# A change to a kernel

A Trainium2 kernel in Tile. Each change is traced through the code before it is run; then its result is given, and at the end why.

## The inputs

From the reference program:

~~~python
D_MODEL = 1024
BATCH = 1
SEQ = 2048
DEPTH = 1
D_MIX = D_MODEL
HEAD_DIM = 64
N_Q_HEADS = 8
N_KV_HEADS = 2
Q_PER_KV = N_Q_HEADS // N_KV_HEADS
D_ATTN = N_Q_HEADS * HEAD_DIM
D_CONV = D_MIX - D_ATTN
CONV_WIDTH = 31
WINDOW = 128
BLOCK = 128
N_BUCKETS = 32
MAX_EXACT = N_BUCKETS // 2
MAX_DISTANCE = 128
D_FF = int(math.ceil(8 * D_MODEL / 3 / 256) * 256)
EPS = 1e-6
D_Q = N_Q_HEADS * HEAD_DIM
D_KV = N_KV_HEADS * HEAD_DIM
D_IN = D_Q + 2 * D_KV + 2 * D_CONV
kernel_name = "hymba_conformer_swa_sink_hybrid"
_drawn_inputs = setup_inputs
def setup_inputs(seed: int = 0) -> dict:
    key = jax.random.key(seed)
    ks = jax.random.split(key, 20)
    f = jnp.float32
    nrm = lambda k, shp, sc: jax.random.normal(k, shp, f) * sc
    gain = lambda k, n: 1.0 + 0.05 * jax.random.normal(k, (n,), f)
    return {
        "x": jax.random.normal(ks[0], (BATCH, SEQ, D_MODEL), f),
        "mix_pre_g": gain(ks[1], D_MODEL),
        "mix_post_g": gain(ks[2], D_MODEL),
        "ffn_pre_g": gain(ks[3], D_MODEL),
        "ffn_post_g": gain(ks[4], D_MODEL),
        "w_in": nrm(ks[5], (D_MODEL, D_IN), D_MODEL ** -0.5),
        "conv_dw": nrm(ks[6], (CONV_WIDTH, D_CONV), CONV_WIDTH ** -0.5),
        "conv_dw_b": nrm(ks[7], (D_CONV,), 0.02),
        "conv_ln_g": gain(ks[8], D_CONV),
        "conv_ln_b": nrm(ks[9], (D_CONV,), 0.02),
        "w_conv_pw": nrm(ks[10], (D_CONV, D_CONV), D_CONV ** -0.5),
        "attn_sinks": nrm(ks[11], (N_Q_HEADS,), 0.5),
        "rel_bias": nrm(ks[12], (N_BUCKETS, N_Q_HEADS), 0.5),
        "w_out": nrm(ks[13], (D_MIX, D_MODEL), D_MIX ** -0.5),
        "w_gate": nrm(ks[14], (D_MODEL, D_FF), D_MODEL ** -0.5),
        "w_up": nrm(ks[15], (D_MODEL, D_FF), D_MODEL ** -0.5),
        "w_down": nrm(ks[16], (D_FF, D_MODEL), D_FF ** -0.5),
    }
def setup_inputs(seed=0):
    import zlib
    import numpy as np
    out = dict(_drawn_inputs(seed))
    spreads = {}
    factors = {'conv_ln_b': 3.676, 'attn_sinks': 8.0}
    for name, (base, spread) in spreads.items():
        noise = np.random.default_rng([zlib.crc32(name.encode()), seed]).standard_normal(out[name].shape)
        drawn = base * np.exp(spread * noise) if base else spread * noise
        out[name] = __import__('jax').numpy.asarray(drawn.astype(out[name].dtype))
    for name, factor in factors.items():
        out[name] = (out[name] * factor).astype(out[name].dtype)
    return out
~~~

## The kernel

This version passes the check below.

~~~python
import math
from contextlib import ExitStack
import numpy as np
import concourse.bacc as bacc
import concourse.bass as bass
import concourse.tile as tile
from concourse import bass_utils, mybir
from concourse._compat import with_exitstack
from concourse.masks import make_identity
F32 = mybir.dt.float32
F32R = mybir.dt.float32r
BF16 = mybir.dt.bfloat16
I32 = mybir.dt.int32
AF = mybir.ActivationFunctionType
ALU = mybir.AluOpType
PSUM = bass.MemoryType.PSUM
DRAM = bass.MemoryType.DRAM
S = 2048
D = 1024
DFF = 2816
P = 128
T = 512
NT = S // T
KC = D // P
NF = DFF // P
TAPS = 31
HALO = TAPS - 1
EPS = 1e-6
NEG = -1e30
W3 = 3 * P
@with_exitstack
def layer_kernel(ctx, tc, x, cols, rows, sinks, relb, onehot, exch, w_in, w_pw, w_out, w_gate, w_up, w_down, out):
    nc = tc.nc
    ctx.enter_context(nc.allow_non_contiguous_dma(reason="broadcast and skewed constant loads"))
    cst = ctx.enter_context(tc.tile_pool(name="cst", bufs=1))
    sb = ctx.enter_context(tc.tile_pool(name="sb", bufs=1))
    ps = ctx.enter_context(tc.tile_pool(name="ps", bufs=1, space=PSUM))
    dr = ctx.enter_context(tc.tile_pool(name="dr", bufs=1, space=DRAM))
    uid = [0]
    lab = ["X0"]
    def nm(s):
        uid[0] += 1
        return f"{s}@{lab[0]}_{uid[0]}"
    def f4(shape=(P, D), dt=F32):
        return sb.tile(list(shape), dt, tag="f4", name=nm("f4"), bufs=10)
    def hl():
        return sb.tile([P, 2, T], F32R, tag="hl", name=nm("hl"), bufs=16)
    def mid(shape=(P, 2, T), dt=F32R):
        return sb.tile(list(shape), dt, tag="mid", name=nm("mid"), bufs=6)
    def f2(shape=(P, T), dt=F32):
        return sb.tile(list(shape), dt, tag="f2", name=nm("f2"), bufs=8)
    def sm(n, dt=F32):
        return sb.tile([P, n], dt, tag="sm", name=nm("sm"), bufs=24)
    def bank(tag, bufs):
        return ps.tile([P, T], F32, tag=tag, name=nm(tag), bufs=bufs)
    mm = lambda: bank("mm", 3)
    tr = lambda: bank("tr", 4)
    cv = lambda: bank("cv", 1)
    act = nc.scalar.activation
    stt = nc.vector.scalar_tensor_tensor
    vtt = nc.vector.tensor_tensor
    vts = nc.vector.tensor_scalar
    ptt = nc.gpsimd.tensor_tensor
    mat = nc.tensor.matmul
    def weight(src):
        raw = sb.tile([P, D], F32, tag="raw", name=nm("raw"), bufs=3)
        nc.sync.dma_start(raw, src)
        w = sb.tile([P, 2, D], F32R, tag="w", name=nm("w"), bufs=4)
        act(w[:, 0], raw, AF.Copy)
        ptt(w[:, 1], raw, w[:, 0].bitcast(F32), ALU.subtract)
        return w
    def rsqrt(ssq, n, mean_over):
        v = sm(n)
        y = sm(n)
        t = sm(n)
        vts(v, ssq, 1.0 / mean_over, EPS, ALU.mult, ALU.add)
        vts(y.bitcast(I32), v.bitcast(I32), 1, None, ALU.logical_shift_right)
        vts(y.bitcast(I32), y.bitcast(I32), -1, 0x5F3759DF, ALU.mult, ALU.add)
        for _ in range(3):
            vtt(t, y, y, ALU.mult)
            stt(t, v, -0.5, t, ALU.mult, ALU.mult)
            stt(y, t, 1.5, y, ALU.add, ALU.mult)
        return y
    def three(o, pairs):
        n = 3 * len(pairs)
        i = 0
        for (sh, sl), (mh, ml) in pairs:
            for a, b in ((sh, mh), (sh, ml), (sl, mh)):
                mat(o, a, b, start=i == 0, stop=i == n - 1)
                i += 1
    ident = cst.tile([P, P], F32, name="ident")
    make_identity(nc, ident)
    NCOL = cols.shape[1]
    colt = cst.tile([P, NCOL], F32, name="colt")
    nc.sync.dma_start(colt, cols)
    g_pre = colt[:, 0:8]
    g_ffn = colt[:, 8:16]
    dwb = colt[:, 16:20]
    ln_g = colt[:, 20:24]
    ln_b = colt[:, 24:28]
    dw = colt[:, 28 : 28 + 4 * TAPS].rearrange("p (c j) -> p c j", c=4)
    half = cst.tile([P, 4 * TAPS + 8], F32, name="half")
    dwh = half[:, : 4 * TAPS].rearrange("p (c j) -> p c j", c=4)
    vts(dwh, dw, 0.5, None, ALU.mult)
    lnh = half[:, 4 * TAPS :]
    vts(lnh, colt[:, 20:28], 0.5, None, ALU.mult)
    snk = cst.tile([P, 8], F32, name="snk")
    nc.sync.dma_start(snk, sinks.partition_broadcast(P))
    nsnk = cst.tile([P, 8], F32, name="nsnk")
    vts(nsnk, snk, -1.0, None, ALU.mult)
    mixT = dr.tile([KC, P, S], F32, name="mixT")
    h_scr = dr.tile([S, D], F32, name="h_scr")
    flip = f2((P, P))
    nc.sync.dma_start(flip, exch)
    rel = cst.tile([33, 8], F32, name="rel")
    nc.vector.memset(rel, 1.0)
    nc.sync.dma_start(rel[0:32], relb)
    oh = f2((P, W3))
    nc.sync.dma_start(oh[0:33], onehot)
    pb = tr()
    mat(pb[0:8, 0:W3], rel, oh[0:33], start=True, stop=True)
    bs = f2((P, W3))
    nc.vector.tensor_copy(bs[0:8], pb[0:8, 0:W3])
    b_scr = dr.tile([8, W3], F32, name="b_scr")
    nc.sync.dma_start(b_scr, bs[0:8])
    bias = []
    for g in range(2):
        t = mid((P, 4, 256), F32)
        rev = f4()
        src = b_scr[4 * g : 4 * g + 4]
        nc.sync.dma_start(
            rev.rearrange("p (h k) -> p h k", h=4),
            bass.AP(tensor=src.tensor, offset=src.offset, ap=[[1, P], [W3, 4], [1, 256]]),
        )
        for n in range(2):
            o = tr()
            mat(o, flip, rev[:, n * T : (n + 1) * T], start=True, stop=True)
            nc.vector.tensor_copy(t.rearrange("p h k -> p (h k)")[:, n * T : (n + 1) * T], o)
        bias.append(t)
    kz = []
    for g in range(2):
        o = 64 * (1 - g)
        row = []
        for _ in range(2):
            k = mid((P, T + P), F32R)
            nc.gpsimd.memset(k[o : o + 64].bitcast(F32), 0.0)
            nc.gpsimd.memset(k[64 * g : 64 * g + 64, 0:P].bitcast(F32), 0.0)
            row.append(k)
        kz.append(row)
    vtok = cst.tile([P, 5, P], F32, name="vtok")
    glu_scr = dr.tile([4, P, S], F32, name="glu_scr")
    hn_scr = dr.tile([S, D], F32, name="hn_scr")
    qs = {}
    def transpose_split(xs, g):
        hn = []
        for k in range(KC):
            b = tr()
            for s in range(4):
                nc.tensor.transpose(b[:, s * P : (s + 1) * P], xs(s, k), ident)
            hk = hl()
            act(hk[:, 0], b, AF.Copy, scale=g[:, k : k + 1])
            stt(hk[:, 1], b, g[:, k : k + 1], hk[:, 0].bitcast(F32), ALU.mult, ALU.subtract)
            hn.append(hk)
        return hn
    def stage_a(t, before_kv):
        L = f"A{t}"
        lab[0] = L
        xs = []
        ssq = sm(4)
        for s in range(4):
            xt = f4()
            r0 = t * T + s * P
            nc.sync.dma_start(xt, x[r0 : r0 + P])
            j = f2((P, D), BF16)
            act(j, xt, AF.Square, accum_out=ssq[:, s : s + 1])
            xs.append(xt)
        r = rsqrt(ssq, 4, D)
        for s in range(4):
            act(xs[s], xs[s], AF.Copy, scale=r[:, s : s + 1])
        hn = transpose_split(lambda s, k: xs[s][:, k * P : (k + 1) * P], g_pre)
        yield 3.5
        lab[0] = L
        def proj(u):
            w = weight(w_in[u]).rearrange("p a (k c) -> p a k c", c=P)
            o = mm()
            three(o, [((w[:, 0, k], w[:, 1, k]), (hn[k][:, 0], hn[k][:, 1])) for k in range(KC)])
            return o
        for c in range(4):
            og = proj(2 * c)
            th = f2()
            act(th, og, AF.Tanh, scale=0.5)
            yield 5.2
            lab[0] = L
            oa = proj(2 * c + 1)
            g = f2()
            stt(g, th, 1.0, oa, ALU.add, ALU.mult)
            nc.sync.dma_start(glu_scr[c, :, t * T : (t + 1) * T], g)
            yield 5.2
            lab[0] = L
        before_kv()
        lab[0] = L
        ok = proj(8)
        for g in range(2):
            sl = slice(64 * g, 64 * g + 64)
            kh, kl = kz[g]
            if t:
                act(kh[sl, 0:P], kh[sl, T : T + P].bitcast(F32), AF.Copy)
                act(kl[sl, 0:P], kl[sl, T : T + P].bitcast(F32), AF.Copy)
            act(kh[sl, P:], ok[sl], AF.Copy)
            vtt(kl[sl, P:], ok[sl], kh[sl, P:].bitcast(F32), ALU.subtract)
        yield 5.2
        lab[0] = L
        ov = proj(9)
        vt = f2()
        act(vt, ov, AF.Copy)
        pv = tr()
        for s in range(4):
            nc.tensor.transpose(pv[:, s * P : (s + 1) * P], vt[:, s * P : (s + 1) * P], ident)
        if t:
            nc.vector.tensor_copy(vtok[:, 0], vtok[:, 4])
        nc.vector.tensor_copy(vtok[:, 1:5].rearrange("p a b -> p (a b)"), pv)
        yield 5.6
        lab[0] = L
        q = []
        for i in range(4):
            oq = proj(10 + i)
            qi = hl()
            act(qi[:, 0], oq, AF.Copy, scale=0.125)
            stt(qi[:, 1], oq, 0.125, qi[:, 0].bitcast(F32), ALU.mult, ALU.subtract)
            q.append(qi)
            yield 5.2
            lab[0] = L
        qs[t] = q
    def stage_b(t):
        L = f"B{t}"
        q = qs[t]
        for b in range(4):
            lab[0] = L
            first = t == 0 and b == 0
            lo = P if first else 0
            tok = slice(b * P, (b + 1) * P)
            win = slice(b * P, b * P + 256)
            mx = sm(8)
            pr = [f4((P, 4, 256)) for _ in range(2)]
            for i in range(4):
                o = tr().rearrange("p (g k) -> p g k", g=2)
                for g in range(2):
                    kh, kl = kz[g]
                    three(o[:, g], [((q[i][:, 0, tok], q[i][:, 1, tok]), (kh[:, win], kl[:, win]))])
                for g in range(2):
                    nc.vector.tensor_tensor_reduce(
                        out=pr[g][:, i, lo:],
                        in0=o[:, g, lo:],
                        in1=bias[g][:, i, lo:],
                        op0=ALU.add,
                        op1=ALU.max,
                        scale=1.0,
                        scalar=NEG,
                        accum_out=mx[:, 4 * g + i : 4 * g + i + 1],
                    )
                yield 0.65
                lab[0] = L
            negm = sm(8)
            stt(negm, mx, -1.0, nsnk, ALU.mult, ALU.min)
            es = sm(8)
            vtt(es, negm, snk, ALU.add)
            act(es, es, AF.Exp)
            den = sm(8)
            for g in range(2):
                for i in range(4):
                    h = 4 * g + i
                    act(
                        pr[g][:, i, lo:],
                        pr[g][:, i, lo:],
                        AF.Exp,
                        bias=negm[:, h : h + 1],
                        accum_out=den[:, h : h + 1],
                    )
            vtt(den, den, es, ALU.add)
            rd = sm(8)
            nc.vector.reciprocal(rd, den)
            yield 0.65
            pt = []
            for g in range(2):
                lab[0] = L
                ptt(
                    pr[g][:, :, lo:],
                    pr[g][:, :, lo:],
                    rd[:, 4 * g : 4 * g + 4].unsqueeze(2).to_broadcast([P, 4, 256 - lo]),
                    ALU.mult,
                )
                pg = f4((P, 2, T))
                for kb in range(1 if first else 0, 2):
                    o = tr()
                    for i in range(4):
                        nc.tensor.transpose(o[:, i * P : (i + 1) * P], pr[g][:, i, kb * P : (kb + 1) * P], ident)
                    act(pg[:, kb], o, AF.Copy)
                pt.append(pg)
                yield 0.9
            lab[0] = L
            o = tr()
            for kb in range(1 if first else 0, 2):
                for g in range(2):
                    sl = slice(64 * g, 64 * g + 64)
                    mat(o[sl], vtok[:, b + kb, sl], pt[g][:, kb], start=first or kb == 0, stop=kb == 1)
            at = f2()
            act(at, o, AF.Copy)
            c0 = t * T + b * P
            nc.sync.dma_start(
                mixT[0:4, :, c0 : c0 + P].rearrange("c p t -> p c t"), at.rearrange("p (c t) -> p c t", c=4)
            )
            yield 1.8
    def stage_c(t):
        L = f"C{t}"
        yt = sb.tile([P, 4, 4 * P], F32, tag="yt", name=f"yt@{L}", bufs=1)
        for c in range(4):
            lab[0] = L
            g = sb.tile([P, HALO + T], F32, tag="glu", name=nm("glu"), bufs=2)
            if t == 0:
                nc.vector.memset(g[:, 0:HALO], 0.0)
                nc.sync.dma_start(g[:, HALO:], glu_scr[c, :, 0:T])
            else:
                nc.sync.dma_start(g, glu_scr[c, :, t * T - HALO : (t + 1) * T])
            y = cv()
            vts(y, g[:, 0:T], dwh[:, c, 0:1], dwb[:, c : c + 1], ALU.mult, ALU.add)
            for j in range(1, TAPS):
                stt(y, g[:, j : j + T], dwh[:, c, j : j + 1], y, ALU.mult, ALU.add)
                yield 0.68
                lab[0] = L
            yc = f2()
            act(yc, y, AF.Copy)
            yield 0.68
            lab[0] = L
            b = tr()
            for s in range(4):
                nc.tensor.transpose(b[:, s * P : (s + 1) * P], yc[:, s * P : (s + 1) * P], ident)
            act(yt[:, :, c * P : (c + 1) * P], b.rearrange("p (s c) -> p s c", c=P), AF.Copy)
            yield 0.1
        lab[0] = L
        mv = sm(8).rearrange("p (s a) -> p s a", a=2)
        for s in range(4):
            st = sm(6)
            nc.vector.bn_stats(st, yt[:, s])
            nc.vector.bn_aggr(mv[:, s], st)
        r = rsqrt(mv[:, :, 1], 4, 1.0)
        nmr = sm(4)
        stt(nmr, mv[:, :, 0], -1.0, r, ALU.mult, ALU.mult)
        yield 4
        lab[0] = L
        for s in range(4):
            act(yt[:, s], yt[:, s], AF.Identity, scale=r[:, s : s + 1], bias=nmr[:, s : s + 1])
        sc = []
        for c in range(4):
            b = tr()
            for s in range(4):
                nc.tensor.transpose(b[:, s * P : (s + 1) * P], yt[:, s, c * P : (c + 1) * P], ident)
            th = f2()
            act(th, b, AF.Tanh, scale=lnh[:, c : c + 1], bias=lnh[:, 4 + c : 5 + c])
            v = f2()
            act(v, b, AF.Identity, scale=ln_g[:, c : c + 1], bias=ln_b[:, c : c + 1])
            stt(v, th, 1.0, v, ALU.add, ALU.mult)
            h = hl()
            act(h[:, 0], v, AF.Copy)
            ptt(h[:, 1], v, h[:, 0].bitcast(F32), ALU.subtract)
            sc.append(h)
            yield 2
            lab[0] = L
        for mp in range(2):
            w = weight(w_pw[mp]).rearrange("p a (m k c) -> p a m k c", m=2, c=P)
            for m in range(2):
                o = mm()
                three(o, [((w[:, 0, m, k], w[:, 1, m, k]), (sc[k][:, 0], sc[k][:, 1])) for k in range(4)])
                z = f2()
                act(z, o, AF.Copy, scale=0.5)
                nc.sync.dma_start(mixT[4 + 2 * mp + m, :, t * T : (t + 1) * T], z)
                yield 2
                lab[0] = L
    def ss(s):
        return slice((s % 4) * P, (s % 4 + 1) * P)
    def block_matmul(acc, units, ng, L):
        for s in range(len(acc)):
            for n in range(2):
                lab[0] = L
                o = tr()
                cs = slice(n * T, (n + 1) * T)
                three(o, [((a[s // 4][:, 0, ss(s)], a[s // 4][:, 1, ss(s)]), (w[:, 0, cs], w[:, 1, cs])) for a, w in units])
                if ng == 0:
                    nc.vector.tensor_copy(acc[s][:, cs], o)
                else:
                    vtt(acc[s][:, cs], acc[s][:, cs], o, ALU.add)
                yield 0.65 * len(units)
    def post_scale(acc, g_row):
        n = len(acc)
        ssq = sm(n)
        for s in range(n):
            j = f2((P, D), BF16)
            act(j, acc[s], AF.Square, accum_out=ssq[:, s : s + 1])
        r = rsqrt(ssq, n, D)
        gb = f4()
        nc.sync.dma_start(gb, rows[g_row].partition_broadcast(P))
        for s in range(n):
            stt(acc[s], acc[s], r[:, s : s + 1], gb, ALU.mult, ALU.mult)
    def stage_w(w, spill, G):
        L = f"W{w}"
        lab[0] = L
        acc = [f4() for _ in range(4)]
        for gi in range(KC // G):
            units = []
            for c in range(G * gi, G * gi + G):
                lab[0] = L
                m = f2()
                nc.sync.dma_start(m, mixT[c, :, w * T : (w + 1) * T])
                a = hl()
                act(a[:, 0], m, AF.Copy)
                vtt(a[:, 1], m, a[:, 0].bitcast(F32), ALU.subtract)
                units.append(([a], weight(w_out[c])))
            yield from block_matmul(acc, units, gi, L)
        lab[0] = L
        post_scale(acc, 0)
        ssq = sm(4)
        hs = []
        for s in range(4):
            xt = f4()
            r0 = w * T + s * P
            nc.sync.dma_start(xt, x[r0 : r0 + P])
            ptt(acc[s], xt, acc[s], ALU.add)
            nc.sync.dma_start(h_scr[r0 : r0 + P], acc[s])
            j = f2((P, D), BF16)
            act(j, acc[s], AF.Square, accum_out=ssq[:, s : s + 1])
        r = rsqrt(ssq, 4, D)
        for s in range(4):
            act(acc[s], acc[s], AF.Copy, scale=r[:, s : s + 1])
            if spill:
                r0 = w * T + s * P
                nc.sync.dma_start(hn_scr[r0 : r0 + P], acc[s])
        yield 0.1
        hns[w] = acc
    def load_hn(w):
        lab[0] = f"W{w}"
        parts = {}
        def get(s, k):
            n = k // 4
            if (s, n) not in parts:
                parts[s, n] = xt = f2()
                r0 = w * T + s * P
                nc.sync.dma_start(xt, hn_scr[r0 : r0 + P, n * T : (n + 1) * T])
            return parts[s, n][:, (k % 4) * P : (k % 4 + 1) * P]
        return get
    hns = {}
    def stage_f(ws, make_hn, finish=None):
        L = f"F{ws[0]}"
        lab[0] = L
        nsub = 4 * len(ws)
        acc = []
        hn_t = []
        mids = {}
        def gate_up(f):
            lab[0] = L
            wg = weight(w_gate[f]).rearrange("p a (k c) -> p a k c", c=P)
            wu = weight(w_up[f]).rearrange("p a (k c) -> p a k c", c=P)
            sgs = []
            for hi in range(len(ws)):
                if len(hn_t) <= hi:
                    hn_t.append(make_hn[hi]())
                lab[0] = L
                hn = hn_t[hi]
                o = mm()
                three(o, [((wg[:, 0, k], wg[:, 1, k]), (hn[k][:, 0], hn[k][:, 1])) for k in range(KC)])
                sg = f2()
                act(sg, o, AF.Silu)
                sgs.append(sg)
                yield 5.2
            ms = []
            for hn, sg in zip(hn_t, sgs):
                lab[0] = L
                o = mm()
                three(o, [((wu[:, 0, k], wu[:, 1, k]), (hn[k][:, 0], hn[k][:, 1])) for k in range(KC)])
                vtt(sg, sg, o, ALU.mult)
                m = mid()
                act(m[:, 0], sg, AF.Copy)
                ptt(m[:, 1], sg, m[:, 0].bitcast(F32), ALU.subtract)
                ms.append(m)
                yield 5.2
            mids[f] = ms
        for f in range(NF + 1):
            if f < NF:
                yield from gate_up(f)
            elif finish:
                finish()
            if f % 2 == 0 and f:
                lab[0] = L
                wd = [weight(w_down[j]) for j in (f - 2, f - 1)]
                if f == 2:
                    acc += [f4() for _ in range(nsub)]
                yield from block_matmul(acc, [(mids[j], w) for j, w in zip((f - 2, f - 1), wd)], f // 2 - 1, L)
        for hi, w in enumerate(ws):
            lab[0] = L
            a = acc[4 * hi : 4 * hi + 4]
            post_scale(a, 1)
            for s in range(4):
                ht = f4()
                r0 = w * T + s * P
                nc.sync.dma_start(ht, h_scr[r0 : r0 + P])
                vtt(ht, ht, a[s], ALU.add)
                nc.sync.dma_start(out[r0 : r0 + P], ht)
    class Lane:
        def __init__(self, rate):
            self.rate = rate
            self.items = []
            self.credit = 0.0
            self.done = set()
        def add(self, name, gen, needs=None):
            self.items.append((name, gen, needs))
        def pump(self, dt):
            self.credit = min(self.credit + dt * self.rate, 6.0)
            while self.items and self.credit > 0:
                name, gen, needs = self.items[0]
                if needs and not needs():
                    self.credit = 0.0
                    return
                try:
                    self.credit -= next(gen)
                except StopIteration:
                    self.done.add(name)
                    self.items.pop(0)
        def until(self, name):
            while name not in self.done:
                assert self.items, name
                n, gen, needs = self.items[0]
                assert not needs or needs(), n
                for _ in gen:
                    pass
                self.done.add(n)
                self.items.pop(0)
    lb = Lane(0.65)
    lc = Lane(0.8)
    lw = Lane(0.5)
    lanes = [lb, lc, lw]
    def run(gen):
        for c in gen:
            for lane in lanes:
                lane.pump(c)
    for t in range(NT):
        run(stage_a(t, (lambda: lb.until(f"B{t-1}")) if t else (lambda: None)))
        lb.add(f"B{t}", stage_b(t))
        lc.add(f"C{t}", stage_c(t))
    lc.until("C0")
    run(stage_w(0, False, 2))
    lb.until("B3")
    for w in range(1, NT):
        lw.add(f"W{w}", stage_w(w, True, 1), lambda w=w: f"C{w}" in lc.done)
    def make(w, loaded):
        def go():
            if w not in hns or loaded:
                lw.until(f"W{w}")
            return transpose_split(load_hn(w) if loaded else (lambda s, k: hns[w][s][:, k * P : (k + 1) * P]), g_ffn)
        return go
    def fin0():
        lc.until("C3")
        lw.until("W3")
    pre = {}
    def fin1():
        pre[3] = make(3, True)()
    run(stage_f([0], [make(0, False)], fin0))
    run(stage_f([1, 2], [make(1, True), make(2, True)], fin1))
    run(stage_f([3], [lambda: pre[3]]))
def _bucket_onehot():
    d = np.arange(P)
    df = np.maximum(d, 1).astype(np.float32)
    large = 16 + (np.log(df / np.float32(16)) / np.float32(math.log(8)) * np.float32(16)).astype(np.int32)
    bucket = np.where(d < 16, d, np.minimum(large, 31))
    oh = np.zeros((33, W3), np.float32)
    oh[32] = NEG
    j = 255 - d
    oh[bucket, j] = 1.0
    oh[32, j] = 0.0
    return oh
def kernel(x, mix_pre_g, mix_post_g, ffn_pre_g, ffn_post_g, w_in, conv_dw, conv_dw_b,
           conv_ln_g, conv_ln_b, w_conv_pw, attn_sinks, rel_bias, w_out,
           w_gate, w_up, w_down):
    f = lambda a: np.asarray(a)
    cc = np.ascontiguousarray
    col = lambda a, n: f(a).reshape(n, P).T
    cols = cc(np.concatenate([
        col(mix_pre_g, 8), col(ffn_pre_g, 8), col(conv_dw_b, 4), col(conv_ln_g, 4), col(conv_ln_b, 4),
        f(conv_dw).reshape(TAPS, 4, P).transpose(2, 1, 0).reshape(P, 4 * TAPS)], axis=1))
    rows = cc(np.stack([f(mix_post_g), f(ffn_post_g)]))
    ar = np.arange(P)
    units = []
    for c in range(4):
        units += [1280 + P * c + ar, 768 + P * c + ar]
    units += [512 + ar, 640 + ar]
    pair = lambda i: np.concatenate([64 * i + np.arange(64), 64 * (4 + i) + np.arange(64)])
    units += [pair(i) for i in range(4)]
    wi = f(w_in)[:, np.concatenate(units)]
    def kblocks(w):
        n = w.shape[1] // P
        return cc(w.reshape(-1, P, n, P).transpose(2, 1, 0, 3).reshape(n, P, -1))
    wo = f(w_out)[np.concatenate([pair(i) for i in range(4)] + [np.arange(512, 1024)])]
    wp = kblocks(f(w_conv_pw)).reshape(2, 2, P, 512).transpose(0, 2, 1, 3).reshape(2, P, D)
    args = [
        ("x", cc(f(x).reshape(S, D))),
        ("cols", cols),
        ("rows", rows),
        ("sinks", cc(f(attn_sinks))),
        ("relb", cc(f(rel_bias))),
        ("onehot", _bucket_onehot()),
        ("exch", cc(np.eye(P, dtype=np.float32)[::-1])),
        ("w_in", kblocks(wi)),
        ("w_pw", cc(wp)),
        ("w_out", cc(wo.reshape(KC, P, D))),
        ("w_gate", kblocks(f(w_gate))),
        ("w_up", kblocks(f(w_up))),
        ("w_down", cc(f(w_down).reshape(NF, P, D))),
    ]
    nc = bacc.Bacc("TRN2", target_bir_lowering=False, num_devices=1)
    aps = [nc.dram_tensor(n, a.shape, F32, kind="ExternalInput").ap() for n, a in args]
    out = nc.dram_tensor("out", (S, D), F32, kind="ExternalOutput").ap()
    with tile.TileContext(nc) as tc:
        layer_kernel(tc, *aps, out)
    nc.finalize()
    res = bass_utils.run_bass_kernel_spmd(nc, [dict(args)], core_ids=[0])
    return res.results[0]["out"].reshape(1, S, D)
~~~

## The check

Each version is built for the chip and then run in the instruction-level simulator with its race detector on. The run must end, and the outputs must be finite and agree with the reference within bounds. A version can fail by a data race, a semaphore race, a deadlock, NaN or inf, wrong values, a read of memory that it has not written, or a refusal by the build. The simulator fills memory that was never written with NaN and refuses most reads of bytes that still belong to an earlier tile. Tile gives a tile its slot at its first write; tiles of one tag take their slots in the order in which the code first writes them, while other ready work may be reordered; a deadlock over slots is found when the kernel is built.

## Change 1, to the kernel above

~~~diff
--- before.py
+++ after.py
@@ -41,20 +41,22 @@
     def nm(s):
         uid[0] += 1
         return f"{s}@{lab[0]}_{uid[0]}"
-    def f4(shape=(P, D), dt=F32):
-        return sb.tile(list(shape), dt, tag="f4", name=nm("f4"), bufs=10)
-    def hl():
-        return sb.tile([P, 2, T], F32R, tag="hl", name=nm("hl"), bufs=16)
-    def mid(shape=(P, 2, T), dt=F32R):
-        return sb.tile(list(shape), dt, tag="mid", name=nm("mid"), bufs=6)
-    def f2(shape=(P, T), dt=F32):
-        return sb.tile(list(shape), dt, tag="f2", name=nm("f2"), bufs=8)
+    BUFS = dict(x=4, p=4, wx=1, gb=2, hl=8, ql=4, chl=5, mid=6, fa=3, at=2, fc=3, glu=2, yt=1, raw=2, w=6)
+    def t_(tag, shape, dt=F32):
+        return sb.tile(list(shape), dt, tag=tag, name=nm(tag), bufs=BUFS[tag])
+    def f4(tag, shape=(P, D)):
+        return t_(tag, shape)
+    def f2(tag, shape=(P, T)):
+        return t_(tag, shape)
+    def hl(tag):
+        return t_(tag, (P, 2, T), F32R)
     def sm(n, dt=F32):
-        return sb.tile([P, n], dt, tag="sm", name=nm("sm"), bufs=24)
+        return sb.tile([P, n], dt, tag="sm" + lab[0][0], name=nm("sm"), bufs=12)
     def bank(tag, bufs):
         return ps.tile([P, T], F32, tag=tag, name=nm(tag), bufs=bufs)
-    mm = lambda: bank("mm", 3)
-    tr = lambda: bank("tr", 4)
+    mm = lambda: bank("mm", 4)
+    tr = lambda: bank("tr", 2)
+    ct = lambda: bank("ct", 1)
     cv = lambda: bank("cv", 1)
     act = nc.scalar.activation
     stt = nc.vector.scalar_tensor_tensor
@@ -62,13 +64,18 @@
     vts = nc.vector.tensor_scalar
     ptt = nc.gpsimd.tensor_tensor
     mat = nc.tensor.matmul
-    def weight(src):
-        raw = sb.tile([P, D], F32, tag="raw", name=nm("raw"), bufs=3)
-        nc.sync.dma_start(raw, src)
-        w = sb.tile([P, 2, D], F32R, tag="w", name=nm("w"), bufs=4)
+    def split_w(raw, tag):
+        w = hl(tag)
         act(w[:, 0], raw, AF.Copy)
         ptt(w[:, 1], raw, w[:, 0].bitcast(F32), ALU.subtract)
         return w
+    def weight(src):
+        raw = t_("raw", (P, 2, T))
+        nc.sync.dma_start(raw, src)
+        return [split_w(raw[:, n], "w") for n in range(2)]
+    def kweight(src):
+        hs = weight(src.rearrange("p (a b) -> p a b", a=2))
+        return [(hs[k // 4][:, 0, (k % 4) * P : (k % 4 + 1) * P], hs[k // 4][:, 1, (k % 4) * P : (k % 4 + 1) * P]) for k in range(KC)]
     def rsqrt(ssq, n, mean_over):
         v = sm(n)
         y = sm(n)
@@ -110,23 +117,23 @@
     vts(nsnk, snk, -1.0, None, ALU.mult)
     mixT = dr.tile([KC, P, S], F32, name="mixT")
     h_scr = dr.tile([S, D], F32, name="h_scr")
-    flip = f2((P, P))
+    flip = f2("fa", (P, P))
     nc.sync.dma_start(flip, exch)
     rel = cst.tile([33, 8], F32, name="rel")
     nc.vector.memset(rel, 1.0)
     nc.sync.dma_start(rel[0:32], relb)
-    oh = f2((P, W3))
+    oh = f2("fa", (P, W3))
     nc.sync.dma_start(oh[0:33], onehot)
     pb = tr()
     mat(pb[0:8, 0:W3], rel, oh[0:33], start=True, stop=True)
-    bs = f2((P, W3))
+    bs = f2("fa", (P, W3))
     nc.vector.tensor_copy(bs[0:8], pb[0:8, 0:W3])
     b_scr = dr.tile([8, W3], F32, name="b_scr")
     nc.sync.dma_start(b_scr, bs[0:8])
     bias = []
     for g in range(2):
-        t = mid((P, 4, 256), F32)
-        rev = f4()
+        t = t_("mid", (P, 4, 256))
+        rev = f4("x")
         src = b_scr[4 * g : 4 * g + 4]
         nc.sync.dma_start(
             rev.rearrange("p (h k) -> p h k", h=4),
@@ -137,27 +144,21 @@
             mat(o, flip, rev[:, n * T : (n + 1) * T], start=True, stop=True)
             nc.vector.tensor_copy(t.rearrange("p h k -> p (h k)")[:, n * T : (n + 1) * T], o)
         bias.append(t)
-    kz = []
-    for g in range(2):
-        o = 64 * (1 - g)
-        row = []
-        for _ in range(2):
-            k = mid((P, T + P), F32R)
-            nc.gpsimd.memset(k[o : o + 64].bitcast(F32), 0.0)
-            nc.gpsimd.memset(k[64 * g : 64 * g + 64, 0:P].bitcast(F32), 0.0)
-            row.append(k)
-        kz.append(row)
+    kz = cst.tile([P, 2, P + T], F32R, name="kz")
+    nc.gpsimd.memset(kz[:, :, 0:P].bitcast(F32), 0.0)
+    junk = cst.tile([P, D], BF16, name="junk")
     vtok = cst.tile([P, 5, P], F32, name="vtok")
     glu_scr = dr.tile([4, P, S], F32, name="glu_scr")
     hn_scr = dr.tile([S, D], F32, name="hn_scr")
     qs = {}
-    def transpose_split(xs, g):
+    def transpose_split(xs, g, tags):
         hn = []
         for k in range(KC):
-            b = tr()
+            tag = tags[k]
+            b = mm()
             for s in range(4):
                 nc.tensor.transpose(b[:, s * P : (s + 1) * P], xs(s, k), ident)
-            hk = hl()
+            hk = hl(tag)
             act(hk[:, 0], b, AF.Copy, scale=g[:, k : k + 1])
             stt(hk[:, 1], b, g[:, k : k + 1], hk[:, 0].bitcast(F32), ALU.mult, ALU.subtract)
             hn.append(hk)
@@ -168,31 +169,30 @@
         xs = []
         ssq = sm(4)
         for s in range(4):
-            xt = f4()
+            xt = f4("x")
             r0 = t * T + s * P
             nc.sync.dma_start(xt, x[r0 : r0 + P])
-            j = f2((P, D), BF16)
-            act(j, xt, AF.Square, accum_out=ssq[:, s : s + 1])
+            act(junk, xt, AF.Square, accum_out=ssq[:, s : s + 1])
             xs.append(xt)
         r = rsqrt(ssq, 4, D)
         for s in range(4):
             act(xs[s], xs[s], AF.Copy, scale=r[:, s : s + 1])
-        hn = transpose_split(lambda s, k: xs[s][:, k * P : (k + 1) * P], g_pre)
+        hn = transpose_split(lambda s, k: xs[s][:, k * P : (k + 1) * P], g_pre, ["hl"] * 8)
         yield 3.5
         lab[0] = L
         def proj(u):
-            w = weight(w_in[u]).rearrange("p a (k c) -> p a k c", c=P)
+            w = kweight(w_in[u])
             o = mm()
-            three(o, [((w[:, 0, k], w[:, 1, k]), (hn[k][:, 0], hn[k][:, 1])) for k in range(KC)])
+            three(o, [(w[k], (hn[k][:, 0], hn[k][:, 1])) for k in range(KC)])
             return o
         for c in range(4):
             og = proj(2 * c)
-            th = f2()
+            th = f2("fa")
             act(th, og, AF.Tanh, scale=0.5)
             yield 5.2
             lab[0] = L
             oa = proj(2 * c + 1)
-            g = f2()
+            g = f2("fa")
             stt(g, th, 1.0, oa, ALU.add, ALU.mult)
             nc.sync.dma_start(glu_scr[c, :, t * T : (t + 1) * T], g)
             yield 5.2
@@ -200,20 +200,16 @@
         before_kv()
         lab[0] = L
         ok = proj(8)
-        for g in range(2):
-            sl = slice(64 * g, 64 * g + 64)
-            kh, kl = kz[g]
-            if t:
-                act(kh[sl, 0:P], kh[sl, T : T + P].bitcast(F32), AF.Copy)
-                act(kl[sl, 0:P], kl[sl, T : T + P].bitcast(F32), AF.Copy)
-            act(kh[sl, P:], ok[sl], AF.Copy)
-            vtt(kl[sl, P:], ok[sl], kh[sl, P:].bitcast(F32), ALU.subtract)
+        if t:
+            act(kz[:, :, 0:P], kz[:, :, T : T + P].bitcast(F32), AF.Copy)
+        act(kz[:, 0, P:], ok, AF.Copy)
+        vtt(kz[:, 1, P:], ok, kz[:, 0, P:].bitcast(F32), ALU.subtract)
         yield 5.2
         lab[0] = L
         ov = proj(9)
-        vt = f2()
+        vt = f2("fa")
         act(vt, ov, AF.Copy)
-        pv = tr()
+        pv = mm()
         for s in range(4):
             nc.tensor.transpose(pv[:, s * P : (s + 1) * P], vt[:, s * P : (s + 1) * P], ident)
         if t:
@@ -224,7 +220,7 @@
         q = []
         for i in range(4):
             oq = proj(10 + i)
-            qi = hl()
+            qi = hl("ql")
             act(qi[:, 0], oq, AF.Copy, scale=0.125)
             stt(qi[:, 1], oq, 0.125, qi[:, 0].bitcast(F32), ALU.mult, ALU.subtract)
             q.append(qi)
@@ -241,24 +237,29 @@
             tok = slice(b * P, (b + 1) * P)
             win = slice(b * P, b * P + 256)
             mx = sm(8)
-            pr = [f4((P, 4, 256)) for _ in range(2)]
-            for i in range(4):
-                o = tr().rearrange("p (g k) -> p g k", g=2)
+            pr = [f4("p", (P, 4, 256)) for _ in range(2)]
+            for ip in range(2):
+                os = [tr().rearrange("p (j k) -> p j k", j=2) for _ in range(2)]
+                for j in range(2):
+                    i = 2 * ip + j
+                    for n, (a, k) in enumerate(((0, 0), (0, 1), (1, 0))):
+                        for g in range(2):
+                            sl = slice(64 * g, 64 * g + 64)
+                            mat(os[g][:, j], q[i][sl, a, tok], kz[sl, k, win], start=n == 0, stop=n == 2)
                 for g in range(2):
-                    kh, kl = kz[g]
-                    three(o[:, g], [((q[i][:, 0, tok], q[i][:, 1, tok]), (kh[:, win], kl[:, win]))])
-                for g in range(2):
-                    nc.vector.tensor_tensor_reduce(
-                        out=pr[g][:, i, lo:],
-                        in0=o[:, g, lo:],
-                        in1=bias[g][:, i, lo:],
-                        op0=ALU.add,
-                        op1=ALU.max,
-                        scale=1.0,
-                        scalar=NEG,
-                        accum_out=mx[:, 4 * g + i : 4 * g + i + 1],
-                    )
-                yield 0.65
+                    for j in range(2):
+                        i = 2 * ip + j
+                        nc.vector.tensor_tensor_reduce(
+                            out=pr[g][:, i, lo:],
+                            in0=os[g][:, j, lo:],
+                            in1=bias[g][:, i, lo:],
+                            op0=ALU.add,
+                            op1=ALU.max,
+                            scale=1.0,
+                            scalar=NEG,
+                            accum_out=mx[:, 4 * g + i : 4 * g + i + 1],
+                        )
+                yield 1.3
                 lab[0] = L
             negm = sm(8)
             stt(negm, mx, -1.0, nsnk, ALU.mult, ALU.min)
@@ -283,13 +284,10 @@
             pt = []
             for g in range(2):
                 lab[0] = L
-                ptt(
-                    pr[g][:, :, lo:],
-                    pr[g][:, :, lo:],
-                    rd[:, 4 * g : 4 * g + 4].unsqueeze(2).to_broadcast([P, 4, 256 - lo]),
-                    ALU.mult,
-                )
-                pg = f4((P, 2, T))
+                for i in range(4):
+                    h = 4 * g + i
+                    vts(pr[g][:, i, lo:], pr[g][:, i, lo:], rd[:, h : h + 1], None, ALU.mult)
+                pg = f4("p", (P, 2, T))
                 for kb in range(1 if first else 0, 2):
                     o = tr()
                     for i in range(4):
@@ -303,7 +301,7 @@
                 for g in range(2):
                     sl = slice(64 * g, 64 * g + 64)
                     mat(o[sl], vtok[:, b + kb, sl], pt[g][:, kb], start=first or kb == 0, stop=kb == 1)
-            at = f2()
+            at = f2("at")
             act(at, o, AF.Copy)
             c0 = t * T + b * P
             nc.sync.dma_start(
@@ -312,10 +310,11 @@
             yield 1.8
     def stage_c(t):
         L = f"C{t}"
-        yt = sb.tile([P, 4, 4 * P], F32, tag="yt", name=f"yt@{L}", bufs=1)
+        lab[0] = L
+        yt = t_("yt", (P, 4, 4 * P))
         for c in range(4):
             lab[0] = L
-            g = sb.tile([P, HALO + T], F32, tag="glu", name=nm("glu"), bufs=2)
+            g = t_("glu", (P, HALO + T))
             if t == 0:
                 nc.vector.memset(g[:, 0:HALO], 0.0)
                 nc.sync.dma_start(g[:, HALO:], glu_scr[c, :, 0:T])
@@ -327,11 +326,11 @@
                 stt(y, g[:, j : j + T], dwh[:, c, j : j + 1], y, ALU.mult, ALU.add)
                 yield 0.68
                 lab[0] = L
-            yc = f2()
+            yc = f2("fc")
             act(yc, y, AF.Copy)
             yield 0.68
             lab[0] = L
-            b = tr()
+            b = ct()
             for s in range(4):
                 nc.tensor.transpose(b[:, s * P : (s + 1) * P], yc[:, s * P : (s + 1) * P], ident)
             act(yt[:, :, c * P : (c + 1) * P], b.rearrange("p (s c) -> p s c", c=P), AF.Copy)
@@ -351,85 +350,96 @@
             act(yt[:, s], yt[:, s], AF.Identity, scale=r[:, s : s + 1], bias=nmr[:, s : s + 1])
         sc = []
         for c in range(4):
-            b = tr()
+            b = ct()
             for s in range(4):
                 nc.tensor.transpose(b[:, s * P : (s + 1) * P], yt[:, s, c * P : (c + 1) * P], ident)
-            th = f2()
+            th = f2("fc")
             act(th, b, AF.Tanh, scale=lnh[:, c : c + 1], bias=lnh[:, 4 + c : 5 + c])
-            v = f2()
+            v = f2("fc")
             act(v, b, AF.Identity, scale=ln_g[:, c : c + 1], bias=ln_b[:, c : c + 1])
             stt(v, th, 1.0, v, ALU.add, ALU.mult)
-            h = hl()
+            h = hl("chl")
             act(h[:, 0], v, AF.Copy)
             ptt(h[:, 1], v, h[:, 0].bitcast(F32), ALU.subtract)
             sc.append(h)
             yield 2
             lab[0] = L
-        for mp in range(2):
-            w = weight(w_pw[mp]).rearrange("p a (m k c) -> p a m k c", m=2, c=P)
-            for m in range(2):
-                o = mm()
-                three(o, [((w[:, 0, m, k], w[:, 1, m, k]), (sc[k][:, 0], sc[k][:, 1])) for k in range(4)])
-                z = f2()
-                act(z, o, AF.Copy, scale=0.5)
-                nc.sync.dma_start(mixT[4 + 2 * mp + m, :, t * T : (t + 1) * T], z)
-                yield 2
-                lab[0] = L
+        for m in range(4):
+            raw = f2("fc")
+            nc.sync.dma_start(raw, w_pw[m])
+            w = split_w(raw, "chl").rearrange("p a (k c) -> p a k c", c=P)
+            o = ct()
+            three(o, [((w[:, 0, k], w[:, 1, k]), (sc[k][:, 0], sc[k][:, 1])) for k in range(4)])
+            z = f2("fc")
+            act(z, o, AF.Copy, scale=0.5)
+            nc.sync.dma_start(mixT[4 + m, :, t * T : (t + 1) * T], z)
+            yield 2
+            lab[0] = L
     def ss(s):
         return slice((s % 4) * P, (s % 4 + 1) * P)
-    def block_matmul(acc, units, ng, L):
+    def block_half(acc, units, n, first, L, bank_of):
+        cs = slice(n * T, (n + 1) * T)
         for s in range(len(acc)):
+            lab[0] = L
+            o = bank_of()
+            three(o, [((a[s // 4][:, 0, ss(s)], a[s // 4][:, 1, ss(s)]), (w[:, 0], w[:, 1])) for a, w in units])
+            if first:
+                nc.vector.tensor_copy(acc[s][:, cs], o)
+            else:
+                vtt(acc[s][:, cs], acc[s][:, cs], o, ALU.add)
+            yield 0.65 * len(units)
+    def load_gb(row):
+        gb = []
+        for n in range(2):
+            t = f2("gb")
+            nc.sync.dma_start(t, rows[row, n * T : (n + 1) * T].partition_broadcast(P))
+            gb.append(t)
+        return gb
+    def post_scale(acc, gb, r):
+        for n in range(2):
+            cs = slice(n * T, (n + 1) * T)
+            stt(acc[:, cs], acc[:, cs], r, gb[n], ALU.mult, ALU.mult)
+    def stage_w(w, spill, G, atag, htag, mtag, bank_of):
+        L = f"W{w}"
+        lab[0] = L
+        acc = [f4(atag) for _ in range(4)]
+        for gi in range(KC // G):
+            lab[0] = L
+            aa = []
+            for c in range(G * gi, G * gi + G):
+                m = f2(mtag)
+                nc.sync.dma_start(m, mixT[c, :, w * T : (w + 1) * T])
+                a = hl(htag)
+                act(a[:, 0], m, AF.Copy)
+                vtt(a[:, 1], m, a[:, 0].bitcast(F32), ALU.subtract)
+                aa.append([a])
+            if G == 1:
+                wh = [[x] for x in weight(w_out[gi].rearrange("p (a b) -> p a b", a=2))]
             for n in range(2):
                 lab[0] = L
-                o = tr()
-                cs = slice(n * T, (n + 1) * T)
-                three(o, [((a[s // 4][:, 0, ss(s)], a[s // 4][:, 1, ss(s)]), (w[:, 0, cs], w[:, 1, cs])) for a, w in units])
-                if ng == 0:
-                    nc.vector.tensor_copy(acc[s][:, cs], o)
-                else:
-                    vtt(acc[s][:, cs], acc[s][:, cs], o, ALU.add)
-                yield 0.65 * len(units)
-    def post_scale(acc, g_row):
-        n = len(acc)
-        ssq = sm(n)
-        for s in range(n):
-            j = f2((P, D), BF16)
-            act(j, acc[s], AF.Square, accum_out=ssq[:, s : s + 1])
-        r = rsqrt(ssq, n, D)
-        gb = f4()
-        nc.sync.dma_start(gb, rows[g_row].partition_broadcast(P))
-        for s in range(n):
-            stt(acc[s], acc[s], r[:, s : s + 1], gb, ALU.mult, ALU.mult)
-    def stage_w(w, spill, G):
-        L = f"W{w}"
-        lab[0] = L
-        acc = [f4() for _ in range(4)]
-        for gi in range(KC // G):
-            units = []
-            for c in range(G * gi, G * gi + G):
-                lab[0] = L
-                m = f2()
-                nc.sync.dma_start(m, mixT[c, :, w * T : (w + 1) * T])
-                a = hl()
-                act(a[:, 0], m, AF.Copy)
-                vtt(a[:, 1], m, a[:, 0].bitcast(F32), ALU.subtract)
-                units.append(([a], weight(w_out[c])))
-            yield from block_matmul(acc, units, gi, L)
-        lab[0] = L
-        post_scale(acc, 0)
+                ws = wh[n] if G == 1 else weight(w_out[2 * gi : 2 * gi + 2, :, n * T : (n + 1) * T].rearrange("c p t -> p c t"))
+                yield from block_half(acc, list(zip(aa, ws)), n, gi == 0, L, bank_of)
+        lab[0] = L
+        gb = load_gb(0)
         ssq = sm(4)
-        hs = []
-        for s in range(4):
-            xt = f4()
+        for s in range(4):
+            act(junk, acc[s], AF.Square, accum_out=ssq[:, s : s + 1])
+        r = rsqrt(ssq, 4, D)
+        ssq2 = sm(4)
+        for s in range(4):
+            lab[0] = L
+            post_scale(acc[s], gb, r[:, s : s + 1])
+            xt = f4("wx")
             r0 = w * T + s * P
             nc.sync.dma_start(xt, x[r0 : r0 + P])
             ptt(acc[s], xt, acc[s], ALU.add)
             nc.sync.dma_start(h_scr[r0 : r0 + P], acc[s])
-            j = f2((P, D), BF16)
-            act(j, acc[s], AF.Square, accum_out=ssq[:, s : s + 1])
-        r = rsqrt(ssq, 4, D)
-        for s in range(4):
-            act(acc[s], acc[s], AF.Copy, scale=r[:, s : s + 1])
+            act(junk, acc[s], AF.Square, accum_out=ssq2[:, s : s + 1])
+            yield 0.1
+        lab[0] = L
+        r2 = rsqrt(ssq2, 4, D)
+        for s in range(4):
+            act(acc[s], acc[s], AF.Copy, scale=r2[:, s : s + 1])
             if spill:
                 r0 = w * T + s * P
                 nc.sync.dma_start(hn_scr[r0 : r0 + P], acc[s])
@@ -441,7 +451,7 @@
         def get(s, k):
             n = k // 4
             if (s, n) not in parts:
-                parts[s, n] = xt = f2()
+                parts[s, n] = xt = f2("fc" if (s % 2) else "at")
                 r0 = w * T + s * P
                 nc.sync.dma_start(xt, hn_scr[r0 : r0 + P, n * T : (n + 1) * T])
             return parts[s, n][:, (k % 4) * P : (k % 4 + 1) * P]
@@ -456,8 +466,8 @@
         mids = {}
         def gate_up(f):
             lab[0] = L
-            wg = weight(w_gate[f]).rearrange("p a (k c) -> p a k c", c=P)
-            wu = weight(w_up[f]).rearrange("p a (k c) -> p a k c", c=P)
+            wg = kweight(w_gate[f])
+            wu = kweight(w_up[f])
             sgs = []
             for hi in range(len(ws)):
                 if len(hn_t) <= hi:
@@ -465,8 +475,8 @@
                 lab[0] = L
                 hn = hn_t[hi]
                 o = mm()
-                three(o, [((wg[:, 0, k], wg[:, 1, k]), (hn[k][:, 0], hn[k][:, 1])) for k in range(KC)])
-                sg = f2()
+                three(o, [(wg[k], (hn[k][:, 0], hn[k][:, 1])) for k in range(KC)])
+                sg = f2("fa")
                 act(sg, o, AF.Silu)
                 sgs.append(sg)
                 yield 5.2
@@ -474,9 +484,9 @@
             for hn, sg in zip(hn_t, sgs):
                 lab[0] = L
                 o = mm()
-                three(o, [((wu[:, 0, k], wu[:, 1, k]), (hn[k][:, 0], hn[k][:, 1])) for k in range(KC)])
+                three(o, [(wu[k], (hn[k][:, 0], hn[k][:, 1])) for k in range(KC)])
                 vtt(sg, sg, o, ALU.mult)
-                m = mid()
+                m = hl("mid")
                 act(m[:, 0], sg, AF.Copy)
                 ptt(m[:, 1], sg, m[:, 0].bitcast(F32), ALU.subtract)
                 ms.append(m)
@@ -489,22 +499,29 @@
                 finish()
             if f % 2 == 0 and f:
                 lab[0] = L
-                wd = [weight(w_down[j]) for j in (f - 2, f - 1)]
                 if f == 2:
-                    acc += [f4() for _ in range(nsub)]
-                yield from block_matmul(acc, [(mids[j], w) for j, w in zip((f - 2, f - 1), wd)], f // 2 - 1, L)
+                    acc += [f4("x" if s < 4 else "p") for s in range(nsub)]
+                for n in range(2):
+                    lab[0] = L
+                    wd = weight(w_down[f - 2 : f, :, n * T : (n + 1) * T].rearrange("c p t -> p c t"))
+                    yield from block_half(acc, [(mids[j], w) for j, w in zip((f - 2, f - 1), wd)], n, f == 2, L, tr)
+        lab[0] = L
+        gb = load_gb(1)
         for hi, w in enumerate(ws):
-            lab[0] = L
-            a = acc[4 * hi : 4 * hi + 4]
-            post_scale(a, 1)
             for s in range(4):
-                ht = f4()
+                a = acc[4 * hi + s]
+                ssq = sm(1)
+                act(junk, a, AF.Square, accum_out=ssq)
+                r = rsqrt(ssq, 1, D)
+                post_scale(a, gb, r)
+                ht = f4("wx")
                 r0 = w * T + s * P
                 nc.sync.dma_start(ht, h_scr[r0 : r0 + P])
-                vtt(ht, ht, a[s], ALU.add)
-                nc.sync.dma_start(out[r0 : r0 + P], ht)
+                vtt(a, ht, a, ALU.add)
+                nc.sync.dma_start(out[r0 : r0 + P], a)
     class Lane:
-        def __init__(self, rate):
+        def __init__(self, rate, lag):
+            self.lag = lag
             self.rate = rate
             self.items = []
             self.credit = 0.0
@@ -519,7 +536,10 @@
                     self.credit = 0.0
                     return
                 try:
+                    p0 = tc.cur_priority
+                    tc.cur_priority = p0 + self.lag
                     self.credit -= next(gen)
+                    tc.cur_priority = p0
                 except StopIteration:
                     self.done.add(name)
                     self.items.pop(0)
@@ -532,9 +552,9 @@
                     pass
                 self.done.add(n)
                 self.items.pop(0)
-    lb = Lane(0.65)
-    lc = Lane(0.8)
-    lw = Lane(0.5)
+    lb = Lane(0.65, 0)
+    lc = Lane(0.8, 300)
+    lw = Lane(0.5, 0)
     lanes = [lb, lc, lw]
     def run(gen):
         for c in gen:
@@ -545,24 +565,26 @@
         lb.add(f"B{t}", stage_b(t))
         lc.add(f"C{t}", stage_c(t))
     lc.until("C0")
-    run(stage_w(0, False, 2))
+    run(stage_w(0, False, 2, "x", "hl", "fa", mm))
     lb.until("B3")
     for w in range(1, NT):
-        lw.add(f"W{w}", stage_w(w, True, 1), lambda w=w: f"C{w}" in lc.done)
+        lw.add(f"W{w}", stage_w(w, True, 1, "p", "ql", "at", tr), lambda w=w: f"C{w}" in lc.done)
+    TG = {0: ["hl"] * 8, 1: ["hl"] * 8, 2: ["ql"] * 4 + ["chl"] * 4, 3: ["hl"] * 8}
     def make(w, loaded):
         def go():
             if w not in hns or loaded:
                 lw.until(f"W{w}")
-            return transpose_split(load_hn(w) if loaded else (lambda s, k: hns[w][s][:, k * P : (k + 1) * P]), g_ffn)
+            return transpose_split(load_hn(w) if loaded else (lambda s, k: hns[w][s][:, k * P : (k + 1) * P]), g_ffn, TG[w])
         return go
     def fin0():
         lc.until("C3")
         lw.until("W3")
+        pre[1] = make(1, True)()
     pre = {}
     def fin1():
         pre[3] = make(3, True)()
     run(stage_f([0], [make(0, False)], fin0))
-    run(stage_f([1, 2], [make(1, True), make(2, True)], fin1))
+    run(stage_f([1, 2], [lambda: pre[1], make(2, True)], fin1))
     run(stage_f([3], [lambda: pre[3]]))
 def _bucket_onehot():
     d = np.arange(P)
@@ -597,7 +619,7 @@
         n = w.shape[1] // P
         return cc(w.reshape(-1, P, n, P).transpose(2, 1, 0, 3).reshape(n, P, -1))
     wo = f(w_out)[np.concatenate([pair(i) for i in range(4)] + [np.arange(512, 1024)])]
-    wp = kblocks(f(w_conv_pw)).reshape(2, 2, P, 512).transpose(0, 2, 1, 3).reshape(2, P, D)
+    wp = kblocks(f(w_conv_pw))
     args = [
         ("x", cc(f(x).reshape(S, D))),
         ("cols", cols),
~~~

### Trace

1. Hunks in order.
- Pools: per-use SBUF tags with `BUFS`; `sm` tag per stage letter, 12 slots; PSUM mm 4, tr 2, ct 1, cv 1.
- `weight` returns two `hl("w")` halves; `kweight` slices them.
- Setup tiles go to `fa`, `mid`, `x`.
- `kz` becomes one cst tile [P,2,640]; `junk` is added; `transpose_split` takes tags and uses `mm`.
- stage_a: tags `x`, `hl`, `fa`, `ql`; one K write.
- stage_b: 64-row score matmuls into two `tr` banks; `vts` scaling; tags `p`, `at`.
- stage_c: `ct`, `fc`, `chl`; four pointwise units.
- `block_half`, `load_gb`, `post_scale`, stage_w with tag arguments.
- `load_hn`: `fc` for odd s, `at` for even s.
- stage_f: halves of `w_down`; `acc` on `x` and `p`; `wx`.
- Lane priority lag; `TG`; `pre[1]` in `fin0`; host `wp` unpaired.

2. PSUM: 4+2+1+1 = 8 banks, equal to the 8 that the Trainium skill's "PSUM — Partial Sum Buffer" gives. It fits.

3. SBUF, bytes per partition. 4096-byte tags: x4+p4+wx1+hl8+ql4+chl5+mid6+raw2+w6 = 40 slots = 163840. 2048-byte tags: gb2+fa3+at2+fc3 = 10 slots = 20480. glu 542×4 = 2168, padded to 2176, ×2 = 4352. yt 8192. Constants: ident 512, colt 608, half 528, snk, nsnk, rel 96, kz 5120, junk 2048, vtok 2560, about 11490. `sm` tags A, B, C, W, F: 5×12×32 = 1920. Total about 210270. The Trainium skill's "SBUF — State Buffer" gives about 208 KiB usable, 212992. The margin is about 2.7 KiB if small tiles pad to 32 bytes; the padding code is not printed.

4. Scores. Do interleaved accumulation groups share a bank? `os[0]` and `os[1]` are two live tiles, so two banks, one per row tile (rows 0–63 for g=0, 64–127 for g=1). In one bank, j=0 runs n=0,1,2 to its end before j=1's `start=n == 0`. That start clears bits but keeps data, so j=0's sum in columns 0–255 survives. Both operands start on the same partition through `sl`. The products (0,0), (0,1), (1,0) match `three`. `kz[:, :, 0:P]` is memset before B0 reads `win` 0:256. The halo copy reads columns 512–640, written in the previous trip, after `before_kv()` has traced B{t-1}. Closed.

5. Stage_b slots. `pr` takes 2 `p` slots and `pg` takes 2 more: 4 of 4. The `tr` ring of 2 is freed by `tensor_tensor_reduce` or `act`, which need `p`, `at` or `smB`. `smB`: mx, negm, es, den, rd are 5 of 12.

6. Weights. `kweight`: half k//4, columns (k%4)×128, equals old column k×128 for k=0, 3, 4, 7. `w_pw[m]` is [128, 512] laid out (k c), matching the rearrange. `chl`: four `sc` plus one `w` is 5 of 5. `fc` in the pointwise loop: raw is freed after the split, z after its DMA. `w_out` with G=2 gives one tile per chunk c for column half n, zipped with `aa` in order. With G=1, `wh[n]` holds half n. In gate_up, wg and wu hold 4 of 6 `w` slots; a W lane holds 2 more and finishes its group before asking again.

7. `x` in F0. W0's `acc` holds all 4 `x` slots until `transpose_split` reads them at f=0. F0's `acc` is first written at f=2 and waits only on those transposes. `mid`: the bias tiles free after B3, traced by `lb.until("B3")` before F0. `load_hn`: s=0,2 on `at` (2 of 2), s=1,3 on `fc`; the n=1 loads wait for the k=3 transposes, which precede k=4 on TensorE. Closed.

8. `pre[1]` in `fin0`, at f=22 of F0. It writes 8 `hl` tiles while `hn_t[0]` holds 8 of 8. The last reader of `hn_t[0]` is gate_up(21), traced earlier. The new tiles wait on earlier work only. `pre[3]` in `fin1` replaces `pre[1]` the same way.

9. `make(2, True)` in F1, gate_up(0), hi=1. `ql` was last used by W3's `a`, `chl` by C3; both were finished in `fin0`. Four of each fit. `mid` in F1: mids[0] and mids[1] are 4 tiles, gate_up(2) adds 2, so 6 of 6 before the down matmul at f=2. At f=3 and f=4 the new tiles take the slots of mids[0] and mids[1], whose readers were traced at f=2. `fa`: two `sgs` of 3. `acc` on `p` follows W3's spill.

10. W lanes on `p`. W1 starts only after `lb.until("B3")`, so no B tile competes. W2's `acc` waits for W1's `hn_scr` stores, traced before W2 begins. `wx` has one slot; each `xt` is freed by its `ptt`. F's `ht` is freed by its `vtt`. W shares `tr` with F0's `block_half`; each bank is written and evacuated before the `yield`.

11. `gb`, 2 slots, holding both halves. W's `gb` is live across the `yield 0.1` steps. F0's `load_gb(1)` comes after `fin0` has completed W3, so no two owners interleave. W0 runs in the main generator while the W lane is empty.

12. `sm` rings. stage_f tail: each s takes ssq, v, y, t, all dead within the trip. stage_w: ssq, 3, ssq2, 3 is 8 of 12. stage_c: mv, four st, three, nmr is 9 of 12. After W's inner `yield 0.1` the loop resets `lab[0] = L`. After `before_kv()` it is reset too. `load_gb` uses a fixed tag.

13. `junk` is only written, always by ScalarE, with repeated writes tracked as dependencies. No reader exists, so nothing unwritten is read. `vts` with `rd[:, h : h + 1]` is an SBUF pointer scalar on partition 0, legal on VectorE; at `first` columns 128–256 are the ones written.

14. Priority. `tc.cur_priority = p0` is skipped on `StopIteration`, so later instructions carry 300 more after each C stage ends in `pump`. Priorities then only rise along trace order after that point. C work is delayed relative to later-traced work. C owns `ct`, `cv`, `fc`, `chl`, `glu`, `yt`, `smC` alone while it runs, so delayed C work blocks no foreign slot ring. Could W take `p`, `ql` or `tr` and wait on C's `mixT` stores? C needs none of these tags, so the wait ends. `load_hn` and `TG[2]` reuse `fc` and `chl` only after C3 in code order, and first writes follow code order. How the scheduler uses `cur_priority` is not printed.

15. DRAM ordering. `mixT`, `h_scr`, `hn_scr` reads are traced after their writes: `needs` checks `lc.done`, `lw.until` precedes `load_hn`, and `h_scr` rows come from finished W stages. The arithmetic keeps the same three-product split and norm order: scale by r and gain, add x, square, second norm.

16. Weighing. No slot cycle, unwritten read or wrong index follows from the printed lines. The nearest risks are the SBUF total, about 2.7 KiB under the limit, and a slot cycle under the lagged priorities with several rings filled exactly. The riskiest new access is the pair of 64-row matmul streams, closed by `os = [tr()... for _ in range(2)]`, which gives each row tile its own bank. The forecast is a pass, with a refusal for space next and a deadlock after it.

Verdict before the run: it passes the check (chance of passing: 57 in 100).

### Result

The version passed the check.

## Why change 1 passed

A near version failed with a data race:

~~~text
PsumBankConflict: PSUM bank conflict (core 0): PE WRITE(tr@B0_135_827) and the earlier PE WRITE(tr@B0_135_827) both use PSUM bank 0, partitions 0-31, and nothing orders them: the earlier instruction is PE instruction #402 and engine PE is only synchronized with PE instructions through #385. PSUM collision: two Tensor Engine matmuls from different row tiles (stationary operands at SBUF partitions 0 and 64, tiling mode 64x128) write the same PSUM bank quadrant (partitions 0-127 and 0-127) without ordering. The PE array runs different row tiles of one tiling mode concurrently; on trn2 this is NRT error 1004 (PSUM_COLLISION) at 4 or more fp32 columns per matmul and silently wrong sums at 1-2 col [cut]
~~~

From that version to this one:

~~~diff
--- before.py
+++ after.py
@@ -239,21 +239,26 @@
             mx = sm(8)
             pr = [f4("p", (P, 4, 256)) for _ in range(2)]
-            for i in range(4):
-                o = tr().rearrange("p (g k) -> p g k", g=2)
+            for ip in range(2):
+                os = [tr().rearrange("p (j k) -> p j k", j=2) for _ in range(2)]
+                for j in range(2):
+                    i = 2 * ip + j
+                    for n, (a, k) in enumerate(((0, 0), (0, 1), (1, 0))):
+                        for g in range(2):
+                            sl = slice(64 * g, 64 * g + 64)
+                            mat(os[g][:, j], q[i][sl, a, tok], kz[sl, k, win], start=n == 0, stop=n == 2)
                 for g in range(2):
-                    sl = slice(64 * g, 64 * g + 64)
-                    three(o[:, g], [((q[i][sl, 0, tok], q[i][sl, 1, tok]), (kz[sl, 0, win], kz[sl, 1, win]))])
-                for g in range(2):
-                    nc.vector.tensor_tensor_reduce(
-                        out=pr[g][:, i, lo:],
-                        in0=o[:, g, lo:],
-                        in1=bias[g][:, i, lo:],
-                        op0=ALU.add,
-                        op1=ALU.max,
-                        scale=1.0,
-                        scalar=NEG,
-                        accum_out=mx[:, 4 * g + i : 4 * g + i + 1],
-                    )
-                yield 0.65
+                    for j in range(2):
+                        i = 2 * ip + j
+                        nc.vector.tensor_tensor_reduce(
+                            out=pr[g][:, i, lo:],
+                            in0=os[g][:, j, lo:],
+                            in1=bias[g][:, i, lo:],
+                            op0=ALU.add,
+                            op1=ALU.max,
+                            scale=1.0,
+                            scalar=NEG,
+                            accum_out=mx[:, 4 * g + i : 4 * g + i + 1],
+                        )
+                yield 1.3
                 lab[0] = L
             negm = sm(8)
~~~

The riskiest place is the score matmul in stage_b. The change drops the zero-padded K tiles and contracts over 64 rows, `q[i][sl, a, tok]` against `kz[sl, k, win]`. So g=0 and g=1 become two row tiles, at partitions 0 and 64, each writing output partitions 0-127.

The Trainium skill's "PSUM — Partial Sum Buffer" states the rule: different row tiles may not access one bank at once, and software must order them. The near version's message agrees, down to error 1004 at 4 or more columns. There `o = tr().rearrange("p (g k) -> p g k", g=2)` put both groups in one bank, and two unordered PE writes hit `tr@B0_135_827`. The kernel before the change has that same line. It was safe there because each `kz[g]` was zeroed on the other 64 partitions and the operands spanned all 128 rows, one row tile.

Here `os = [tr().rearrange("p (j k) -> p j k", j=2) for _ in range(2)]` gives each g its own live tile, the two `tr` banks. Within a bank, j=0 finishes n=0,1,2 before j=1's `start=n == 0`, which by the same page clears bits and keeps data. A chip run: not run.

The trace in hindsight. Step 4 decided it, naming the tiles `os[0]` and `os[1]` that separate the row tiles; step 16 quotes their line. Step 3 recounts to 210272 bytes, under about 208 KiB.

Step 14 is false in "Priorities then only rise along trace order": each C step in `pump` that yields adds 300 and then restores `p0`. Step 7 is too wide in "the n=1 loads wait for the k=3 transposes": `fc` has 3 slots and n=0 takes 2, so the s=1 load need not wait for them.

Step 3 guessed the padding, and step 14 rested on the unprinted use of `cur_priority`. The result settles both doubts for the build: the space fits and no slot deadlock was found.

To carry over. When a change cuts matmul operands to partition slices such as 0-63 and 64-127, check that each slice writes its own PSUM tile; disjoint columns of one bank do not separate row tiles. Then check that groups sharing a bank and a 32-partition quadrant each finish before the next `start` there.
